# A change to a kernel

A Trainium2 kernel in raw Bass. Each change is traced through the code before it is run; then its result is given, and at the end why.

## The inputs

From the reference program:

~~~python
D_MODEL = 1024
BATCH = 1
SEQ = 512
DEPTH = 1
DEC_BATCH = 8
DEC_SEQ = 1
PAST_LEN = 4096
PAGE_SIZE = 128
HEAD_DIM = 64
N_HEADS_TOTAL = D_MODEL // HEAD_DIM
N_ATT_HEADS = N_HEADS_TOTAL // 2
N_RWKV_HEADS = N_HEADS_TOTAL - N_ATT_HEADS
ATT_WIDTH = N_ATT_HEADS * HEAD_DIM
RWKV_WIDTH = N_RWKV_HEADS * HEAD_DIM
DIL_PATTERNS = ((128, 1), (512, 4), (2048, 16))
MAX_WIN = max(w for w, _ in DIL_PATTERNS)
Q_BLOCK = 128
DECAY_LORA = max(32, int(round(1.8 * D_MODEL ** 0.5 / 32.0)) * 32)
AAA_LORA = max(32, int(round(1.8 * D_MODEL ** 0.5 / 32.0)) * 32)
GATE_LORA = max(32, int(round(0.6 * D_MODEL ** 0.8 / 32.0)) * 32)
D_FF = 256 * int(round(8 * D_MODEL / 3 / 256))
CONV_W = 3
LN_EPS = 1e-5
GN_EPS = 64e-5
ALPHA = (2.0 * DEPTH) ** 0.25
BETA = (8.0 * DEPTH) ** -0.25
RW_SPLITS = (RWKV_WIDTH, 2 * RWKV_WIDTH, 3 * RWKV_WIDTH, 3 * RWKV_WIDTH + DECAY_LORA, 3 * RWKV_WIDTH + DECAY_LORA + AAA_LORA)
IN_COLS = 3 * ATT_WIDTH + RW_COLS
~~~

The reference program's inputs, by name, type and shape:

~~~text
x_prompt: float32 [1, 512, 1024]
x_sample: float32 [8, 1, 1024]
cache_k_win: float32 [1, 8, 2048, 8, 64]
cache_v_win: float32 [1, 8, 2048, 8, 64]
state_shift: float32 [1, 8, 1024]
state_wkv: float32 [1, 8, 8, 64, 64]
state_conv: float32 [1, 8, 2, 2816]
w_in: float32 [1, 1024, 3360]
mu_shift: float32 [1, 1824]
w0: float32 [1, 512]
w_lora_up: float32 [1, 64, 512]
a0: float32 [1, 512]
a_lora_up: float32 [1, 64, 512]
g_lora_up: float32 [1, 160, 512]
k_k: float32 [1, 512]
k_a: float32 [1, 512]
r_k: float32 [1, 8, 64]
gn_w: float32 [1, 512]
gn_b: float32 [1, 512]
w_out: float32 [1, 1024, 1024]
ln1_g: float32 [1, 1024]
ln1_b: float32 [1, 1024]
w_ffn_in: float32 [1, 1024, 5632]
conv_w: float32 [1, 3, 2816]
conv_b: float32 [1, 2816]
w_ffn_out: float32 [1, 2816, 1024]
ln2_g: float32 [1, 1024]
ln2_b: float32 [1, 1024]
~~~

## The kernel

This version passes the check below. Parts that the changes do not touch are left out, as marked.

~~~python
import math
from contextlib import ExitStack
import numpy as np
import concourse.bass as bass
from concourse import mybir
F32 = mybir.dt.float32
F32R = mybir.dt.float32r
ALU = mybir.AluOpType
ACT = mybir.ActivationFunctionType
AX = mybir.AxisListType.X
P = 128
D = 1024
T = 512
B = 8
HD = 64
H = 8
AW = H * HD
# ... lines 18 to 22 left out
TB = T // P
CC = AW // P
XC = T + 2 * B
XH = XC // 2
# ... lines 27 to 31 left out
DEC = math.exp(-0.5)
# ... lines 33 to 37 left out
J_KK, J_R, J_K, J_V = (3 + i * CC for i in range(4))
# ... lines 39 to 42 left out
S_DOWN = S_FF + 2 * FT
N_SLOTS = S_DOWN + 3 * KT
NPAR = N_RW + 7 * CC + 4 * KT + 4 * FT + 2 + 4
# ... lines 46 to 52 stand in the diff
C_KK = C_A0 + CC
C_KA = C_KK + CC
C_RK = C_KA + CC
# ... lines 56 to 63 left out
C_EPS = C_CB + FT
C_QUAD = C_EPS + 2
def slot_plan():
    plan = [(s, 0, KT, True, True) for s in range(S_DOWN)]
    for m in range(KT):
        for i, (a, b) in enumerate(DOWN):
            plan.append((S_DOWN + m, a, b - a, i == 0, i == len(DOWN) - 1))
    return plan
def shape_constants():
    i = np.arange(P)
    c = {}
    c["ident"] = np.eye(P, dtype=np.float32)
# ... lines 76 to 88 stand in the diff
    c["dist"] = dist.astype(np.float32)
    c["lcount"] = np.where(n > 0, np.log(np.maximum(n, 1)), NEG).astype(np.float32)
    far = np.full((NSB, P), -1)
# ... lines 92 to 97 left out
    sb = np.where(far >= 0, np.log(np.maximum(m, 1)) - slope[:, None, None] * far, NEG)
# ... lines 99 to 103 left out
def layer(nc, a):
# ... lines 105 to 107 left out
    def sem(name):
        return perm.enter_context(nc.semaphore(name))
    def sb(stack, name, shape, dt=F32):
        return stack.enter_context(nc.sbuf_tensor(name, shape, dt))
    banks = perm.enter_context(nc.psum_tensor("banks", [P, 8, 512], F32))
# ... lines 113 to 115 left out
    ident = sb(perm, "ident", [P, P])
# ... lines 117 to 119 left out
    mixa_lo = sb(perm, "mixa_lo", [P, CC, TC], F32R)
    def col(k):
        return par[:, k:k + 1]
# ... lines 123 to 130 stand in the diff
    pa = ExitStack()
    x_hi = sb(pa, "x_hi", [P, KT, XC], F32R)
# ... lines 133 to 135 left out
    dist = sb(pa, "dist", [P, T])
    lcount = sb(pa, "lcount", [P, T])
# ... lines 138 to 144 left out
    kv = sb(pa, "kv", [P, NKV, NSB * AW])
    srow = sb(pa, "srow", [B, 3 * AW])
    qs = sb(pa, "qs", [P, AW])
    sscore = sb(pa, "sscore", [P, NSB, B * H])
    sprob = sb(pa, "sprob", [P, NSB, B * H])
    ssoft = qs[0:B * H, 0:NSB * P]
    sbias = sb(pa, "sbias", [B * H, NSB * P])
# ... lines 152 to 163 stand in the diff
    ssa = sb(pb, "ssa", [P, 2, 32])
    gath = sb(pb, "gath", [P, CC, 6, B])
    sixr = sb(pb, "sixr", [6 * B, AW])
    yrow = sb(pb, "yrow", [B, AW])
    swk = w_raw[:, :, :].rearrange("p a n -> p (a n)").rearrange("p (v k) -> p v k", k=HD)
# ... lines 169 to 186 stand in the diff
    mixb_lo = sb(pb3, "mixb_lo", [P, CC, TC], F32R)
    sq = sb(pb3, "sq", [P, 2, XC])
# ... lines 189 to 191 left out
    pb.close()
    mixer.close()
# ... lines 194 to 257 left out
    outs = sem("outs")
# ... lines 259 to 269 left out
    ends_in = sem("ends_in")
    ends_done = sem("ends_done")
# ... lines 272 to 289 left out
    edec_done = sem("edec_done")
    qb_done = sem("qb_done")
    vt_ps = sem("vt_ps")
    vt_done = sem("vt_done")
    bt_ps = sem("bt_ps")
    bt_done = sem("bt_done")
    sc_ps = sem("sc_ps")
    sc_done = sem("sc_done")
    xt_done = sem("xt_done")
    x0_ps = sem("x0_ps")
    x0_done = sem("x0_done")
    p_ps = sem("p_ps")
# ... lines 302 to 316 stand in the diff
    gn_v = sem("gn_v")
    gn_r = sem("gn_r")
# ... lines 319 to 353 left out
        def own(signal):
            count[signal.name] = count.get(signal.name, 0) + 1
            engine.wait_ge(signal, count[signal.name])
# ... lines 357 to 361 left out
    def _(sp):
        def weights(s):
            _, _, n, _, _ = plan[s]
# ... lines 365 to 368 left out
        def cache(i):
            src, off = (a["ck"], AW) if i < B else (a["cv"], 2 * AW)
# ... lines 371 to 379 left out
            rows = src[b].rearrange("r h d -> r (h d)")
            sp.dma_start(kv[:, r, 0:AW], rows[PAST - P:PAST, :]).then_inc(kv_landed[r], 16)
            sp.dma_start(kv[0:96, r, AW:2 * AW], rows[PAST - 512:PAST - 128:4, :]).then_inc(kv_landed[r], 16)
            sp.dma_start(kv[0:96, r, 2 * AW:3 * AW], rows[0:PAST - 512:16, :]).then_inc(kv_landed[r], 16)
            sp.dma_start(kv[96:97, r, AW:2 * AW], srow[b:b + 1, off:off + AW]).then_inc(kv_landed[r], 16)
        weights(0)
        weights(1)
        for n, t in (("ident", ident), ("par", par), ("head_sum", head_sum), ("head_mean", head_mean),
# ... lines 388 to 390 left out
            sp.dma_start(t[:], a[n]).then_inc(const_landed, 16)
        sp.dma_start(a["shift_out"], a["x_last"]).then_inc(outs, 16)
        for s in range(2, N_IN):
            weights(s)
            if s == FIRST_TICK + 2:
                for i in range(NKV):
                    cache(i)
                sp.dma_start(a["att_out"], att[:, CC:3 * CC, :]).then_inc(outs, 16)
            if s >= FIRST_TICK + 5:
                cache(s - FIRST_TICK - 5 + NKV)
        sp.wait_ge(a_pv, UNITS)
        sp.dma_start(pt[:, 0, :], a["own_head"]).then_inc(s_own_landed, 16)
        for i in range(N_IN - FIRST_TICK - 5 + NKV, 2 * B):
            cache(i)
        sp.wait_ge(w_hi_ready, N_IN)
        sp.wait_ge(w_lo_ready, N_IN)
        for v in range(2):
            sp.dma_start(swk[64 * v:64 * v + 64], a["swkv"][:, 32 * v:32 * v + 32, :]).then_inc(wkv_landed, 16)
        sp.wait_ge(ga_row, 1)
        for v in range(2):
            for q in range(6):
                if q == 3:
                    continue
                sp.dma_start(svec[64 * v:64 * v + 64, q, :],
                             sixr[q * B:q * B + B, :].rearrange("b (h k) -> b h k", k=HD)).then_inc(sv_landed, 16)
            sp.dma_start(sval[64 * v:64 * v + 64, :],
                         sixr[3 * B:4 * B, :].rearrange("b (h k) -> b h k", k=HD)[:, :, 32 * v:32 * v + 32])\
                .then_inc(sv_landed, 16)
        sp.wait_ge(sw_a, 6)
        for v in range(2):
            sp.dma_start(a["swkv_out"][:, 32 * v:32 * v + 32, :], swk[64 * v:64 * v + 64]).then_inc(state_left, 16)
        sp.wait_ge(sw_y, 1)
# ... lines 423 to 430 stand in the diff
        sp.wait_ge(gn_lo, CC)
        sp.wait_ge(outs, 48)
        sp.dma_start(z[:, :, :], a["xc"]).then_inc(z_landed, 16)
        sp.dma_start(cstate[:, :, :], a["cstate"]).then_inc(z_landed, 16)
        for s in range(N_IN + 2, N_SLOTS):
            weights(s)
        sp.wait_ge(tail_done, FT)
        sp.dma_start(a["conv_out"], tail[:, :, :]).then_inc(outs, 16)
        for m in range(KT):
            sp.wait_ge(ln_o, KT + m + 1)
            sp.dma_start(a["y_out"][:, m, :], z[:, m, :]).then_inc(outs, 16)
        sp.wait_ge(outs, 16 * (4 + KT))
    @block.gpsimd
    def _(pool):
        own = settled(pool)
        def w_low(s):
            n = plan[s][2]
            pool.wait_ge(w_hi_ready, s + 1)
            pool.tensor_tensor(w_lo[:, s % 2, 0:n * P], w_raw[:, s % 2, 0:n * P],
                               w_hi[:, s % 2, 0:n * P].bitcast(F32), ALU.subtract).then_inc(w_lo_ready, 1)
# ... lines 451 to 457 left out
        def products(b):
# ... lines 459 to 461 left out
            rows = kv[:, r, :].rearrange("p (t n) -> p t n", t=NSB)
# ... lines 463 to 498 left out
    def _(ac):
        own = settled(ac)
# ... lines 501 to 583 left out
        ac.activation(ssoft[:, :], ssoft[:, :], ACT.Exp, bias=sstat[:, 0:1], accum_out=sstat[:, 1:2]).then_inc(s_exp, 1)
        own(s_exp)
        ac.wait_ge(rw_ready, N_RW)
        ac.activation(rw[0:64, J_WA, :], rw[0:64, J_WA, :], ACT.Tanh).then_inc(lo_act, 1)
        own(lo_act)
        ac.activation(rw[:, J_G:J_G + 2, :], rw[:, J_G:J_G + 2, :], ACT.Sigmoid).then_inc(lo_act, 1)
        own(lo_act)
        ac.wait_ge(slot_used, N_IN)
        ac.wait_ge(outs, 32)
        for c in range(CC):
            for i, (dst, bias) in enumerate(((yy, C_W0), (aa, C_A0))):
                g = 2 * c + i
                ac.wait_ge(lora_ps, g + 1)
                ac.activation(dst[:, c, :].rearrange("p (a b) -> p a b", a=2), bank2(g)[:, :, 0:XH], ACT.Sigmoid,
                              bias=col(bias + c)).then_inc(lora_out, 1)
                own(lora_out)
        for tb in range(TB):
            ac.wait_ge(vt_ps, tb + 1)
            ac.activation(vt[:, tb, :], banks[:, 6, :], ACT.Copy).then_inc(vt_done, 1)
# ... lines 603 to 607 left out
        for c in range(CC):
# ... lines 609 to 611 left out
            ac.activation(tmp[:, 0, :], rw[:, J_KK + c, :], ACT.Square).then_inc(kk_sq, 1)
            own(kk_sq)
            ac.wait_ge(kk_cl, c + 1)
            ac.activation(tmp[:, 1, :], tmp[:, 1, :], ACT.Sqrt).then_inc(kk_rt, 1)
            own(kk_rt)
# ... lines 617 to 624 stand in the diff
        own(ga_row)
        ac.wait_ge(s_sum, 1)
# ... lines 627 to 686 stand in the diff
                ac.wait_ge(gn_v, c - 1)
            ac.activation(sq[:, c % 2, :], yy[:, c, :], ACT.Square).then_inc(gn_q, 1)
            own(gn_q)
        def gn_root(c):
            ac.wait_ge(gn_v, c + 1)
            ac.activation(sd[:, c % 2, :].rearrange("p (a b) -> p a b", a=2), banks[:, 6:8, 0:XH], ACT.Sqrt,
                          bias=col(C_EPS + 1)).then_inc(gn_r, 1)
            own(gn_r)
        def gn_high(c):
            ac.wait_ge(gn_o, c + 1)
            ac.activation(mixb_hi[:, c, 0:T], yy[:, c, 0:T], ACT.Copy).then_inc(gn_hi, 1)
            own(gn_hi)
            ac.activation(mixb_hi[:, c, T:TC], yy[:, c, T + 1:XC:2], ACT.Copy).then_inc(gn_hi, 1)
# ... lines 700 to 713 left out
        def norm_act(k):
# ... lines 715 to 722 left out
            ac.activation(lsd[:, :].rearrange("p (a b) -> p a b", a=2), banks[:, 6:8, 0:TH], ACT.Sqrt,
                          bias=col(C_EPS)).then_inc(ln_r, 1)
            own(ln_r)
            if k == 0:
                for c in range(KT):
                    ac.wait_ge(ln_o, c + 1)
                    ac.activation(x1_hi[:, c, :], z[:, c, :], ACT.Copy).then_inc(ln_hi, 1)
# ... lines 730 to 756 left out
    def _(ve):
        own = settled(ve)
        chain = [0]
        def link(ins):
            chain[0] += 1
            ins.then_inc(dve, 1)
            ve.wait_ge(dve, chain[0])
        def tt(out, a0, a1, op):
            return ve.tensor_tensor(out, a0, a1, op)
        def stt(out, a0, s, a1, op0, op1):
            return ve.scalar_tensor_tensor(out, a0, s, a1, op0, op1)
# ... lines 768 to 794 left out
        def norm(q):
# ... lines 796 to 799 left out
            tt(onrm[:, :].rearrange("p (h d) -> p h d", d=HD), banks[:, 6, :].rearrange("p (h d) -> p h d", d=HD),
               rinv[:, q * H:(q + 1) * H].unsqueeze(2).broadcast_to([P, H, HD]), ALU.mult).then_inc(a_norm, 1)
            own(a_norm)
        def mix_lo(q):
            ve.wait_ge(a_mix_hi, q + 1)
            tt(mixa_lo[:, :, q * P:q * P + P], banks[:, 6, :].rearrange("p (c t) -> p c t", c=CC),
               mixa_hi[:, :, q * P:q * P + P].bitcast(F32), ALU.subtract).then_inc(a_mix_lo, 1)
# ... lines 807 to 835 left out
        def own_heads(g):
            ve.wait_ge(s_own_landed, 16)
            ve.wait_ge(s_pv, 4 * g + 4)
            tt(sw[:, g, :], banks[:, 7, :], pt[:, 0, :], ALU.mult).then_inc(s_own, 1)
            own(s_own)
        ve.wait_ge(slot_used, N_IN)
        ve.wait_ge(outs, 32)
        ve.tensor_copy(gath[:, :, 3, :], rw[:, J_V:J_V + CC, T + 1:XC:2]).then_inc(ga_done, 1)
# ... lines 844 to 849 stand in the diff
            ve.tensor_scalar(kk, k, col(C_KK + c), None, ALU.mult).then_inc(kk_in, 1)
            own(kk_in)
# ... lines 852 to 854 left out
            link(ve.tensor_scalar(tmp[:, 2, :], aa[:, c, :], col(C_KA + c), onemka[:, c:c + 1], ALU.mult, ALU.add))
            link(tt(k, k, tmp[:, 2, :], ALU.mult))
            stt(tmp[:, 2, :], r, col(C_RK + c), k, ALU.mult, ALU.mult).then_inc(bo_in, 1)
            own(bo_in)
            ve.wait_ge(kk_ps, c + 1)
# ... lines 860 to 868 stand in the diff
            tt(aa[:, c, :], kk, aa[:, c, :], ALU.mult).then_inc(kk_done, 1)
            own(kk_done)
            ve.wait_ge(bo_ps, c + 1)
            ve.wait_ge(vt_done, TB)
            tt(v.rearrange("p (a b) -> p a b", a=2), banks[:, 2 * (c % 2):2 * (c % 2) + 2, 0:XH],
# ... lines 874 to 876 left out
                own_heads(c // 2)
        for q, src in ((0, rw[:, J_R:J_R + CC]), (1, yy), (2, rw[:, J_K:J_K + CC]), (4, rw[:, J_KK:J_KK + CC]),
# ... lines 879 to 972 stand in the diff
                    own(sw_sa)
                if n == 2 and l == 1:
# ... lines 975 to 988 stand in the diff
            tt(y2, y2, banks[:, 4:6, 0:XH], ALU.subtract).then_inc(gn_c, 1)
            own(gn_c)
        def gn_scale(c):
            ve.wait_ge(gn_r, c + 1)
            link(ve.reciprocal(rsd[:, :], sd[:, c % 2, :]))
            link(tt(yy[:, c, :], yy[:, c, :], rsd[:, :], ALU.mult))
            link(stt(yy[:, c, :], yy[:, c, :], col(C_GW + c), rw[:, J_V + c, :], ALU.mult, ALU.add))
            ve.wait_ge(gate_ps, c + 1)
            y2 = yy[:, c, :].rearrange("p (a b) -> p a b", a=2)
            tt(y2, y2, bank2(c)[:, :, 0:XH], ALU.mult).then_inc(gn_o, 1)
# ... lines 999 to 1014 left out
        def residual(k, o, c):
            ve.wait_ge(slot_used, done(o))
            z2 = z[:, c, :].rearrange("p (a b) -> p a b", a=2)
            stt(z2, z2, ALPHA, bank2(o)[:, :, 0:TH], ALU.mult, ALU.add).then_inc(z_ready, 1)
            own(z_ready)
        def norm_dve(k):
            ve.wait_ge(ln_m, k + 1)
            for c in range(KT):
                z2 = z[:, c, :].rearrange("p (a b) -> p a b", a=2)
                tt(z2, z2, banks[:, 4:6, 0:TH], ALU.subtract).then_inc(ln_c, 1)
# ... lines 1025 to 1073 left out
    def _(pe):
        def product(s, hi, lo, width, free, beside=None):
            o, k0, n, first, last = plan[s]
# ... lines 1077 to 1090 left out
        def mm(out, l, r, start=True, stop=True):
            return pe.matmul(out, l, r, start=start, stop=stop)
# ... lines 1093 to 1108 left out
        def scores(u):
            q, h = divmod(u, H)
            lo, n = 64 * (h % 2), (q + 1) * P
# ... lines 1112 to 1222 left out
        for c in range(CC):
            ins = pe.transpose(banks[0:6 * B, 6, c * P:(c + 1) * P], gath[:, c, :, :].rearrange("p q b -> p (q b)"),
                               ident[:, :])
        ins.then_inc(ga_ps, 1)
        pe.wait_ge(s_own, 2)
        for g in range(2):
            for c in range(CC):
                ins = mm(banks[:, 7, c * B + 4 * g:c * B + 4 * g + 4], sw[:, g, c * P:(c + 1) * P],
                         par[:, C_QUAD:C_QUAD + 4])
# ... lines 1232 to 1258 stand in the diff
                    pe.wait_ge(x0_done, 2 * n + g + 1)
                else:
# ... lines 1261 to 1337 stand in the diff
        pe.wait_ge(d_done, 2 * (NLEV - 1) * TB)
# ... lines 1339 to 1350 stand in the diff
            for half in range(2):
                ins = mm(banks[:, 4 + half, 0:XH], head_mean[:, :], yy[:, c, half * XH:(half + 1) * XH])
# ... lines 1353 to 1360 left out
        def gate(c):
            if c >= 2:
                pe.wait_ge(gn_o, c - 1)
            for half in range(2):
                o, hs = bank2(c)[:, half, 0:XH], slice(half * XH, (half + 1) * XH)
# ... lines 1366 to 1438 left out
def kernel(**inputs):
# ... lines 1440 to 1456 left out
    rows = [mu_tiles] + [w[n].reshape(-1, P) for n in
# ... lines 1458 to 1490 left out
    new = slice(T + 1, XC, 2)
# ... lines 1492 to 1498 left out
~~~

## The check

Each version is built for the chip and then run in the instruction-level simulator with its race detector on. The run must end, and the outputs must be finite and agree with the reference within bounds. A version can fail by a data race, a semaphore race, a deadlock, NaN or inf, wrong values, a read of memory that it has not written, or a refusal by the build. The simulator fills memory that was never written with NaN and refuses most reads of bytes that still belong to an earlier tile.

## Change 1, to the kernel above

~~~diff
--- before.py
+++ after.py
@@ -46,7 +46,9 @@
 NSB = 3
 NKV = 3
 UNITS = TB * H
-NLEV = 7
+CH = 64
+NCH = T // CH
+NLEV = 6
 C_MU = 0
 C_W0 = C_MU + N_RW
 C_A0 = C_W0 + CC
@@ -76,13 +78,16 @@
     c["head_sum"] = (i[:, None] // HD == i[None, :] // HD).astype(np.float32)
     c["head_mean"] = c["head_sum"] / HD
     c["all_mean"] = np.full((P, P), 1.0 / D, np.float32)
-    lev = np.zeros((P, NLEV, P), np.float32)
+    k, t = i % CH, np.arange(CH)
+    lev = np.zeros((P, NLEV + 1, CH), np.float32)
     for l in range(NLEV):
-        t, s = i[:, None] >> l, i[None, :] >> l
-        lev[:, l] = (t % 2 == 1) & (s == t - 1)
-    lev[:, 0] = lev[:, 0].T.copy()
+        row, at = k[:, None] >> l, t[None, :] >> l
+        if l == 0:
+            row, at = at, row
+        lev[:, l] = (row % 2 == 1) & (at == row - 1)
+    lev[:, NLEV] = k[:, None] == t[None, :]
     c["level"] = lev
-    before, upto = i[:, None] < i[None, :], i[:, None] <= i[None, :]
+    before, upto = k[:, None] < t[None, :], k[:, None] <= t[None, :]
     c["causal"] = np.concatenate([before, upto, before, upto], 1).astype(np.float32)
     dist = (T - P) + i[:, None] - np.arange(T)[None, :]
     n = (dist >= 0) * ((dist <= 128) * 1 + (dist % 4 == 0) * 1 + (dist % 16 == 0) * 1)
@@ -123,8 +128,8 @@
     mixer = ExitStack()
     head_sum = sb(mixer, "head_sum", [P, P])
     head_mean = sb(mixer, "head_mean", [P, P])
-    level = sb(mixer, "level", [P, NLEV, P])
-    causal = sb(mixer, "causal", [P, 4 * P])
+    level = sb(mixer, "level", [P, NLEV + 1, CH])
+    causal = sb(mixer, "causal", [P, 4 * CH])
     rw = sb(mixer, "rw", [P, N_RW + CC, XC])
     low_up = sb(mixer, "low_up", [P, AW])
     gate_up = sb(mixer, "gate_up", [P, 2, AW])
@@ -152,12 +157,12 @@
     sstat = sb(pa, "sstat", [B * H, 4])
     pa.close()
     pb = ExitStack()
-    cum = sb(pb, "cum", [P, CC, TB, P + 1])
+    cum = sb(pb, "cum", [P, CC, NCH, CH + 1])
     aa = sb(pb, "aa", [P, CC, XC])
     yy = sb(pb, "yy", [P, CC, XC])
     vt = sb(pb, "vt", [P, TB, AW])
-    refs = sb(pb, "refs", [P, 2, CC * TB])
-    ends = sb(pb, "ends", [P, 2, CC * TB])
+    refs = sb(pb, "refs", [P, CC, NCH])
+    dec = sb(pb, "dec", [P, CC, NCH])
     swt = sb(pb, "swt", [P, 32, HD])
     svec = sb(pb, "svec", [P, 6, HD])
     sval = sb(pb, "sval", [P, 32])
@@ -169,18 +174,22 @@
     pb1 = ExitStack()
     tmp = sb(pb1, "tmp", [P, 3, XC])
     onemka = sb(pb1, "onemka", [P, CC])
-    ones = sb(pb1, "ones", [P, P])
+    ones = sb(pb1, "ones", [P, NCH * (CH + 1)])
     pb1.close()
     pb2 = ExitStack()
-    edec = sb(pb2, "edec", [P, 2, CC, P + 1])
-    ms = sb(pb2, "ms", [P, 2, H, 4 * P])
-    xx = sb(pb2, "xx", [P, H, 2, P])
-    xf = sb(pb2, "xf", [P, H, P])
-    pm = sb(pb2, "pm", [P, H, P])
-    btok = sb(pb2, "btok", [P, 2, AW])
-    nr = sb(pb2, "nr", [P, 2, AW // 2])
-    uu = sb(pb2, "uu", [P, AW])
-    st = sb(pb2, "st", [P, 2, CC * HD])
+    edec = sb(pb2, "edec", [P, 2, 2, NCH, CH + 1])
+    ms = sb(pb2, "ms", [P, 2, H, 4 * CH])
+    xx = sb(pb2, "xx", [P, H, 2, CH])
+    xf = sb(pb2, "xf", [P, H, CH])
+    pm = sb(pb2, "pm", [P, H, CH])
+    rhs2 = sb(pb2, "rhs2", [P, H, 2 * HD])
+    atok = sb(pb2, "atok", [P, AW])
+    ktok = sb(pb2, "ktok", [P, AW])
+    nwu = sb(pb2, "nwu", [P, H, 2 * HD])
+    mt = sb(pb2, "mt", [P, 2, CC * HD])
+    nv = sb(pb2, "nv", [P, 2, CC * HD])
+    snew = sb(pb2, "snew", [P, CC * HD])
+    st = sb(pb2, "st", [P, NCH + 1, CC * HD])
     pb2.close()
     pb3 = ExitStack()
     mixb_hi = sb(pb3, "mixb_hi", [P, CC, TC], F32R)
@@ -302,15 +311,19 @@
     p_done = sem("p_done")
     d_ps = sem("d_ps")
     d_done = sem("d_done")
-    r_ps = sem("r_ps")
-    r_done = sem("r_done")
-    u_ps = sem("u_ps")
-    u_done = sem("u_done")
-    y_ps = sem("y_ps")
-    y_done = sem("y_done")
-    st_ps = sem("st_ps")
+    b1_ps = sem("b1_ps")
+    b1_done = sem("b1_done")
+    wu_ps = sem("wu_ps")
+    wu_done = sem("wu_done")
+    mr_ps = sem("mr_ps")
+    mr_done = sem("mr_done")
+    ny_ps = sem("ny_ps")
+    nv_done = sem("nv_done")
+    y0_done = sem("y0_done")
+    ch_ps = sem("ch_ps")
     st_done = sem("st_done")
-    st_zero = sem("st_zero")
+    yi_ps = sem("yi_ps")
+    yi_done = sem("yi_done")
     gn_m = sem("gn_m")
     gn_c = sem("gn_c")
     gn_q = sem("gn_q")
@@ -423,8 +436,8 @@
         for v in range(2):
             sp.dma_start(yrow[:, :].rearrange("b (h k) -> b h k", k=HD)[:, :, 32 * v:32 * v + 32],
                          ssa[64 * v:64 * v + 64, 1, :]).then_inc(y_landed, 16)
-        sp.wait_ge(st_done, TB)
-        sp.dma_start(a["wkv_out"], st[:, 0, :]).then_inc(outs, 16)
+        sp.wait_ge(st_done, NCH)
+        sp.dma_start(a["wkv_out"], st[:, NCH, :]).then_inc(outs, 16)
         sp.wait_ge(state_left, 32)
         for s in range(N_IN, N_IN + 2):
             weights(s)
@@ -617,8 +630,15 @@
         ac.wait_ge(ga_done, 6)
         ac.activation(gath[:, :, 1, :], gath[:, :, 1, :], ACT.Exp, scale=-DEC).then_inc(ga_exp, 1)
         own(ga_exp)
-        ac.wait_ge(ends_in, 4)
-        ac.activation(ends[:, :, :], ends[:, :, :], ACT.Exp).then_inc(ends_done, 1)
+        for c in range(CC):
+            ac.wait_ge(ends_in, c + 1)
+            if c >= 2:
+                ac.wait_ge(qb_done, 4 * (c - 1))
+            for i, sign in enumerate((-DEC, DEC)):
+                ac.activation(edec[:, c % 2, i, :, :], cum[:, c, :, :], ACT.Exp, scale=sign).then_inc(edec_done, 1)
+                own(edec_done)
+        ac.wait_ge(ends_in, CC + 1)
+        ac.activation(dec[:, :, :], dec[:, :, :], ACT.Exp, scale=DEC).then_inc(ends_done, 1)
         own(ends_done)
         ac.wait_ge(ga_ps, 1)
         ac.activation(sixr[:, :], banks[0:6 * B, 6, :], ACT.Copy).then_inc(ga_row, 1)
@@ -627,60 +647,64 @@
         ac.activation(mixa_hi[:, :, T:TC], banks[:, 7, 0:CC * B].rearrange("p (c b) -> p c b", c=CC), ACT.Copy)\
             .then_inc(s_mix_hi, 1)
         own(s_mix_hi)
-        def decays(n):
-            if n >= 1:
-                ac.wait_ge(qb_done, 4 * n)
-            for c in range(CC):
-                k = c * TB + n
-                for i, sign in enumerate((-DEC, DEC)):
-                    ac.activation(edec[:, i, c, :], cum[:, c, n, :], ACT.Exp, scale=sign, bias=refs[:, i, k:k + 1])\
-                        .then_inc(edec_done, 1)
-                    own(edec_done)
         def x0_copy(n):
             for g in range(2):
                 ac.wait_ge(x0_ps, 2 * n + g + 1)
-                ac.activation(xx[:, 4 * g:4 * g + 4, 0, :], banks[:, 4 + g, :].rearrange("p (h s) -> p h s", h=4),
-                              ACT.Copy).then_inc(x0_done, 1)
+                ac.activation(xx[:, 4 * g:4 * g + 4, 0, :],
+                              banks[:, 4 + g, 0:256].rearrange("p (h s) -> p h s", h=4), ACT.Copy).then_inc(x0_done, 1)
                 own(x0_done)
-        def r_copy(n):
-            ac.wait_ge(r_ps, n + 1)
-            ac.activation(nr[:, :, :], banks[:, 6:8, 0:AW // 2], ACT.Copy, scale=-1.0).then_inc(r_done, 1)
-            own(r_done)
-        def u_copy(n):
-            ac.wait_ge(u_ps, n + 1)
-            ac.activation(uu[:, :], banks[:, 6, :], ACT.Copy).then_inc(u_done, 1)
-            own(u_done)
-        def y_copy(n):
-            ac.wait_ge(y_ps, n + 1)
-            ac.activation(yy[:, :, n * P:n * P + P], banks[:, 7, :].rearrange("p (c t) -> p c t", c=CC), ACT.Copy)\
-                .then_inc(y_done, 1)
-            own(y_done)
+        def b1_copy(n):
+            ac.wait_ge(b1_ps, n + 1)
+            ac.activation(rhs2[:, :, HD:2 * HD], banks[:, 2, :].rearrange("p (h v) -> p h v", h=H), ACT.Copy)\
+                .then_inc(b1_done, 1)
+            own(b1_done)
+        def wu_copy(n):
+            for g in range(2):
+                ac.wait_ge(wu_ps, 2 * n + g + 1)
+                ac.activation(nwu[:, 4 * g:4 * g + 4, :], banks[:, 2 + g, :].rearrange("p (h v) -> p h v", h=4),
+                              ACT.Copy, scale=-1.0).then_inc(wu_done, 1)
+                own(wu_done)
+        def ny_copy(n):
+            ac.wait_ge(ny_ps, n + 1)
+            for j in range(2):
+                ac.activation(nv[:, j, :], banks[:, 2 + j, 0:256], ACT.Copy).then_inc(nv_done, 1)
+                own(nv_done)
+            for j in range(2):
+                q = 2 * n + j
+                ac.activation(yy[:, :, q * CH:(q + 1) * CH],
+                              banks[:, 2 + j, 256:512].rearrange("p (c t) -> p c t", c=CC), ACT.Copy)\
+                    .then_inc(y0_done, 1)
+                own(y0_done)
+        def token_copy(n):
+            for i in range(3):
+                ac.wait_ge(bt_ps, 3 * n + i + 1)
+                src = banks[:, 6 + i % 2, :]
+                if i < 2:
+                    ac.activation((atok if i == 0 else ktok)[:, :], src, ACT.Copy).then_inc(bt_done, 1)
+                else:
+                    ac.activation(rhs2[:, :, 0:HD], src.rearrange("p (h k) -> p h k", h=H), ACT.Copy)\
+                        .then_inc(bt_done, 1)
+                own(bt_done)
         ac.wait_ge(s_mix_lo, 1)
-        decays(0)
         x0_copy(0)
         for c in range(CC):
             ac.activation(rw[:, J_V + c, :], rw[:, J_V + c, :], ACT.Identity, bias=col(C_GB + c)).then_inc(vb_done, 1)
             own(vb_done)
         for n in range(TB):
             if n >= 1:
-                r_copy(n - 1)
-            if n + 1 < TB:
-                decays(n + 1)
-            if n >= 1:
-                u_copy(n - 1)
-                y_copy(n - 1)
-            for i in range(2):
-                ac.wait_ge(bt_ps, 2 * n + i + 1)
-                ac.activation(btok[:, i, :], banks[:, 6 + i, :], ACT.Copy).then_inc(bt_done, 1)
-                own(bt_done)
+                b1_copy(n - 1)
+                wu_copy(n - 1)
+                ny_copy(n - 1)
+            token_copy(n)
             if n + 1 < TB:
                 x0_copy(n + 1)
         ac.wait_ge(y_rows_ps, 1)
         ac.activation(yy[:, :, T + 1:XC:2], banks[:, 4, 0:CC * B].rearrange("p (c b) -> p c b", c=CC), ACT.Copy)\
             .then_inc(y_dec, 1)
         own(y_dec)
-        for f in (r_copy, u_copy, y_copy):
-            f(TB - 1)
+        b1_copy(TB - 1)
+        wu_copy(TB - 1)
+        ny_copy(TB - 1)
         def gn_square(c):
             ac.wait_ge(gn_c, c + 1)
             if c >= 2:
@@ -844,6 +868,7 @@
         own(ga_done)
         link(ve.tensor_scalar(onemka[:, :], par[:, C_KA:C_KA + CC], -1.0, 1.0, ALU.mult, ALU.add))
         link(ve.memset(ones[:, :], 1.0))
+        link(ve.memset(ones[:, 0:NCH * (CH + 1):CH + 1], 0.0))
         link(ve.memset(cum[:, :, :, 0:1], 0.0))
         for c in range(CC):
             r, k, v, kk = (rw[:, j + c, :] for j in (J_R, J_K, J_V, J_KK))
@@ -860,9 +885,9 @@
             ve.tensor_scalar(tmp[:, 1, :].rearrange("p (a b) -> p a b", a=2), banks[:, 4:6, 0:XH], 1e-24, None,
                              ALU.max).then_inc(kk_cl, 1)
             own(kk_cl)
-            for n in range(TB):
-                link(ve.tensor_tensor_scan(cum[:, c, n, 1:P + 1], ones[:, :], yy[:, c, n * P:n * P + P], 0.0,
-                                           ALU.mult, ALU.add))
+            link(ve.tensor_copy(cum[:, c, :, 1:CH + 1], yy[:, c, 0:T].rearrange("p (n t) -> p n t", t=CH)))
+            x = cum[:, c, :, :].rearrange("p n t -> p (n t)")
+            link(ve.tensor_tensor_scan(x, ones[:, :], x, 0.0, ALU.mult, ALU.add))
             ve.wait_ge(kk_rt, c + 1)
             link(ve.reciprocal(tmp[:, 1, :], tmp[:, 1, :]))
             link(tt(kk, kk, tmp[:, 1, :], ALU.mult))
@@ -879,94 +904,97 @@
                        (5, aa)):
             ve.tensor_copy(gath[:, :, q, :], src[:, :, T + 1:XC:2]).then_inc(ga_done, 1)
             own(ga_done)
-        mid = cum[:, :, :, 64]
-        for i, sign in enumerate((DEC, -DEC)):
-            ve.tensor_scalar(refs[:, i, :].rearrange("p (c n) -> p c n", c=CC), mid, sign, None, ALU.mult)\
-                .then_inc(ends_in, 1)
+        link(ve.tensor_copy(refs[:, :, :], cum[:, :, :, CH // 2]))
+        for c in range(CC):
+            x = cum[:, c, :, :]
+            tt(x, x, refs[:, c, :].unsqueeze(2).broadcast_to([P, NCH, CH + 1]), ALU.subtract).then_inc(ends_in, 1)
             own(ends_in)
-        ve.tensor_copy(ends[:, 0, :], refs[:, 1, :]).then_inc(ends_in, 1)
-        own(ends_in)
-        stt(ends[:, 1, :].rearrange("p (c n) -> p c n", c=CC), cum[:, :, :, P], -DEC,
-            refs[:, 0, :].rearrange("p (c n) -> p c n", c=CC), ALU.mult, ALU.add).then_inc(ends_in, 1)
+        link(tt(dec[:, :, 0:NCH - 1], cum[:, :, 1:NCH, 0], cum[:, :, 0:NCH - 1, CH], ALU.subtract))
+        ve.tensor_scalar(dec[:, :, NCH - 1:NCH], cum[:, :, NCH - 1:NCH, CH], -1.0, None, ALU.mult).then_inc(ends_in, 1)
         own(ends_in)
         ve.wait_ge(s_mix_hi, 1)
         tt(mixa_lo[:, :, T:TC], banks[:, 7, 0:CC * B].rearrange("p (c b) -> p c b", c=CC),
            mixa_hi[:, :, T:TC].bitcast(F32), ALU.subtract).then_inc(s_mix_lo, 1)
         own(s_mix_lo)
-        def transform(n):
-            tok = slice(n * P, n * P + P)
-            ve.wait_ge(edec_done, 8 * (n + 1))
-            for x, e in ((rw[:, J_KK:J_KK + CC, tok], edec[:, 0, :, 0:P]),
-                         (rw[:, J_R:J_R + CC, tok], edec[:, 0, :, 1:P + 1]),
-                         (aa[:, :, tok], edec[:, 1, :, 1:P + 1]),
-                         (rw[:, J_K:J_K + CC, tok], edec[:, 1, :, 1:P + 1])):
+        def transform(c):
+            ve.wait_ge(edec_done, 2 * (c + 1))
+            for j, x, e in ((J_KK, rw, edec[:, c % 2, 0, :, 0:CH]), (J_R, rw, edec[:, c % 2, 0, :, 1:CH + 1]),
+                            (0, aa, edec[:, c % 2, 1, :, 1:CH + 1]), (J_K, rw, edec[:, c % 2, 1, :, 1:CH + 1])):
+                x = x[:, j + c, 0:T].rearrange("p (n t) -> p n t", t=CH)
                 tt(x, x, e, ALU.mult).then_inc(qb_done, 1)
                 own(qb_done)
+        eye = level[:, NLEV, :]
         def masked(n):
-            for h in range(H):
-                ve.wait_ge(sc_ps, H * n + h + 1)
-                tt(ms[:, n % 2, h, :], banks[:, h % 4, :], causal[:, :], ALU.mult).then_inc(sc_done, 1)
-                own(sc_done)
             for g in range(2):
+                ve.wait_ge(sc_ps, 2 * n + g + 1)
+                for p in range(2):
+                    tt(ms[:, n % 2, 4 * g + p:4 * g + 4:2, :],
+                       banks[:, 2 * g + p, :].rearrange("p (c s) -> p c s", c=2),
+                       causal[:, :].unsqueeze(1).broadcast_to([P, 2, 4 * CH]), ALU.mult).then_inc(sc_done, 1)
+                    own(sc_done)
                 hs = slice(4 * g, 4 * g + 4)
-                link(tt(pm[:, hs, :], ms[:, n % 2, hs, 0:P], level[:, 0, :].unsqueeze(1).broadcast_to([P, 4, P]),
+                link(tt(pm[:, hs, :], ms[:, n % 2, hs, 0:CH], level[:, 0, :].unsqueeze(1).broadcast_to([P, 4, CH]),
                         ALU.mult))
-                tt(xx[:, hs, 1, :], ident[:, :].unsqueeze(1).broadcast_to([P, 4, P]), pm[:, hs, :], ALU.subtract)\
+                tt(xx[:, hs, 1, :], eye.unsqueeze(1).broadcast_to([P, 4, CH]), pm[:, hs, :], ALU.subtract)\
                     .then_inc(xt_done, 1)
                 own(xt_done)
-        def by_tile(x):
-            return x.rearrange("p (c v) -> p c v", c=CC)
-        def per_tile(i, n):
-            return ends[:, i, n::TB].unsqueeze(2).broadcast_to([P, CC, HD])
-        def state_in(n):
-            tt(by_tile(st[:, 1, :]), by_tile(st[:, 0, :]), per_tile(0, n), ALU.mult).then_inc(st_zero, 1)
-            own(st_zero)
-        def state_out(n):
-            ve.wait_ge(st_ps, n + 1)
-            link(tt(st[:, 1, :], st[:, 1, :], banks[:, 6, 0:CC * HD], ALU.add))
-            tt(by_tile(st[:, 0, :]), by_tile(st[:, 1, :]), per_tile(1, n), ALU.mult).then_inc(st_done, 1)
-            own(st_done)
-        def halves(h0, n, l):
+        def halves(n, l):
             for g in range(2):
                 k = (NLEV - 1) * 2 * n + 2 * (l - 1) + g
                 hs = slice(4 * g, 4 * g + 4)
                 ve.wait_ge(p_ps, k + 1)
-                if l < NLEV - 1:
-                    tt(pm[:, hs, :], banks[:, 4 + g, :].rearrange("p (h s) -> p h s", h=4),
-                       level[:, l, :].unsqueeze(1).broadcast_to([P, 4, P]), ALU.mult).then_inc(p_done, 1)
-                    own(p_done)
-                else:
-                    ve.tensor_copy(pm[64:P, hs, 0:64], banks[64:P, 4 + g, 0:256].rearrange("p (h s) -> p h s", h=4))\
-                        .then_inc(p_done, 1)
-                    own(p_done)
+                tt(pm[:, hs, :], banks[:, 4 + g, 0:256].rearrange("p (h s) -> p h s", h=4),
+                   level[:, l, :].unsqueeze(1).broadcast_to([P, 4, CH]), ALU.mult).then_inc(p_done, 1)
+                own(p_done)
+        def updates(n, l):
             for g in range(2):
                 k = (NLEV - 1) * 2 * n + 2 * (l - 1) + g
                 hs = slice(4 * g, 4 * g + 4)
                 ve.wait_ge(d_ps, k + 1)
-                d = banks[:, 2 * g:2 * g + 2, :].rearrange("p a (i j s) -> p (a i) j s", i=2, j=2)
-                if l < NLEV - 2:
-                    tt(xx[:, hs, :, :].rearrange("p h a s -> p (h a s)"),
-                       xx[:, hs, :, :].rearrange("p h a s -> p (h a s)"),
-                       banks[:, 2 * g:2 * g + 2, :].rearrange("p a b -> p (a b)"), ALU.subtract).then_inc(d_done, 1)
-                    own(d_done)
-                elif l == NLEV - 2:
-                    link(tt(xx[:, hs, 0, :], xx[:, hs, 0, :], d[:, :, 0, :], ALU.subtract))
-                    tt(xf[:, hs, :], xx[:, hs, 1, :], d[:, :, 1, :], ALU.subtract).then_inc(d_done, 1)
-                    own(d_done)
+                if l < NLEV - 1:
+                    x = xx[:, hs, :, :].rearrange("p h a s -> p (h a s)")
+                    tt(x, x, banks[:, g, :], ALU.subtract).then_inc(d_done, 1)
                 else:
-                    ve.tensor_scalar(xf[0:64, hs, 64:P], banks[0:64, 2 * g, 0:256].rearrange("p (h s) -> p h s", h=4),
-                                     -1.0, None, ALU.mult).then_inc(d_done, 1)
-                    own(d_done)
-        ve.wait_ge(ends_done, 1)
-        link(ve.memset(st[:, 0, :], 0.0))
+                    tt(xf[:, hs, :], xx[:, hs, 1, :], banks[:, g, 0:256].rearrange("p (h s) -> p h s", h=4),
+                       ALU.subtract).then_inc(d_done, 1)
+                own(d_done)
+        def transitions(n):
+            ve.wait_ge(mr_ps, n + 1)
+            for j in range(2):
+                q = 2 * n + j
+                tt(mt[:, j, :].rearrange("p (c k) -> p c k", c=CC),
+                   banks[:, 6 + j, 0:256].rearrange("p (c k) -> p c k", c=CC),
+                   eye.unsqueeze(1).broadcast_to([P, CC, CH]), ALU.add).then_inc(mr_done, 1)
+                own(mr_done)
+                r = rw[:, J_R:J_R + CC, q * CH:(q + 1) * CH]
+                tt(r, r, banks[:, 6 + j, 256:512].rearrange("p (c t) -> p c t", c=CC), ALU.add).then_inc(mr_done, 1)
+                own(mr_done)
+        def chain_state(q):
+            ve.wait_ge(nv_done, q + 1)
+            new = nv[:, q % 2, :]
+            if q >= 1:
+                ve.wait_ge(ch_ps, q)
+                link(tt(snew[:, :], nv[:, q % 2, :], banks[:, 2, 0:256], ALU.add))
+                new = snew[:, :]
+            tt(st[:, q + 1, :].rearrange("p (c v) -> p c v", c=CC), new.rearrange("p (c v) -> p c v", c=CC),
+               dec[:, :, q].unsqueeze(2).broadcast_to([P, CC, HD]), ALU.mult).then_inc(st_done, 1)
+            own(st_done)
+        def add_y(n):
+            ve.wait_ge(yi_ps, n + 1)
+            ve.wait_ge(y0_done, 2 * n + 2)
+            skip = CH if n == 0 else 0
+            y = yy[:, :, n * P + skip:n * P + P]
+            tt(y, y, banks[:, 3, :].rearrange("p (c t) -> p c t", c=CC)[:, :, skip:P], ALU.add).then_inc(yi_done, 1)
+            own(yi_done)
         ve.memset(yy[:, :, T:XC:2], 0.0).then_inc(y_pad, 1)
         own(y_pad)
-        transform(0)
+        for c in range(CC):
+            transform(c)
+        ve.wait_ge(ends_done, 1)
         masked(0)
-        state_in(0)
         for n in range(TB):
             for l in range(1, NLEV):
-                halves(0, n, l)
+                halves(n, l)
                 if n == 0 and l == 1:
                     ve.wait_ge(sw_a, 1)
                     ve.tensor_reduce(ssa[:, 0, :], swt[:, :, :], AX, ALU.add).then_inc(sw_sa, 1)
@@ -975,14 +1003,20 @@
                     ve.wait_ge(sw_a, 7)
                     ve.tensor_reduce(ssa[:, 1, :], swt[:, :, :], AX, ALU.add).then_inc(sw_y, 1)
                     own(sw_y)
-                if l == 3 and n + 1 < TB:
-                    transform(n + 1)
-                if l == 4 and n >= 1:
-                    state_out(n - 1)
-                    state_in(n)
+                if l == 5 and n >= 1:
+                    chain_state(2 * n - 2)
+                updates(n, l)
+                if l == 3 and n >= 1:
+                    transitions(n - 1)
+            if n >= 1:
+                chain_state(2 * n - 1)
+                add_y(n - 1)
             if n + 1 < TB:
                 masked(n + 1)
-        state_out(TB - 1)
+        transitions(TB - 1)
+        chain_state(NCH - 2)
+        chain_state(NCH - 1)
+        add_y(TB - 1)
         def gn_center(c):
             ve.wait_ge(gn_m, c + 1)
             y2 = yy[:, c, :].rearrange("p (a b) -> p a b", a=2)
@@ -1232,27 +1266,34 @@
         ins.then_inc(s_sum, 1)
         def head(h):
             return 64 * (h % 2), h // 2, slice(h * HD, (h + 1) * HD)
+        def rows(j):
+            return slice(CH * j, CH * j + CH)
         def chunk_scores(n):
-            pe.wait_ge(qb_done, 4 * n + 4)
+            pe.wait_ge(qb_done, 4 * CC)
             pe.wait_ge(bo_done, CC)
             if n >= 1:
                 pe.wait_ge(d_done, 2 * (NLEV - 1) * n)
-            tok = slice(n * P, n * P + P)
-            for h in range(H):
-                lo, c, _ = head(h)
-                if h >= 4:
-                    pe.wait_ge(sc_done, H * n + h - 3)
-                for i, w in enumerate((aa[lo:lo + 64, c, tok], rw[lo:lo + 64, J_K + c, tok])):
-                    ins = mm(banks[:, h % 4, 2 * P * i:2 * P * (i + 1)].rearrange("p (a t) -> p a t", a=2), w,
-                             rw[lo:lo + 64, J_KK + c:J_R + c + 1:CC, tok])
+            for g in range(2):
+                if g == 1 and n >= 2:
+                    pe.wait_ge(st_done, 2 * n - 2)
+                    pe.wait_ge(yi_done, n - 1)
+                for c in (2 * g, 2 * g + 1):
+                    for i, x in enumerate((aa[:, c, :], rw[:, J_K + c, :])):
+                        for j in range(2):
+                            tok = slice((2 * n + j) * CH, (2 * n + j + 1) * CH)
+                            for p in range(2):
+                                o = banks[rows(j), 2 * g + p, 256 * (c % 2) + 2 * CH * i:256 * (c % 2) + 2 * CH * (i + 1)]
+                                ins = mm(o.rearrange("p (a t) -> p a t", a=2), x[rows(p), tok],
+                                         rw[rows(p), J_KK + c:J_R + c + 1:CC, tok])
                 ins.then_inc(sc_ps, 1)
             for g in range(2):
                 pe.wait_ge(xt_done, 2 * n + g + 1)
                 for i in range(4):
-                    ins = pe.transpose(banks[:, 4 + g, i * P:(i + 1) * P], xx[:, 4 * g + i, 1, :], ident[:, :])
+                    for j in range(2):
+                        ins = mm(banks[rows(j), 4 + g, i * CH:(i + 1) * CH], xx[rows(j), 4 * g + i, 1, :],
+                                 level[rows(j), NLEV, :])
                 ins.then_inc(x0_ps, 1)
-        def one_level(n, l):
-            last = l == NLEV - 1
+        def half_products(n, l):
             for g in range(2):
                 k = (NLEV - 1) * 2 * n + 2 * (l - 1) + g
                 if l == 1:
@@ -1261,77 +1302,106 @@
                     pe.wait_ge(d_done, k - 1)
                 for i in range(4):
                     h = 4 * g + i
-                    if last:
-                        ins = mm(banks[64:P, 4 + g, i * 64:(i + 1) * 64], ms[0:64, n % 2, h, 64:P], xx[0:64, h, 0, 0:64])
-                    else:
-                        ins = mm(banks[:, 4 + g, i * P:(i + 1) * P], ms[:, n % 2, h, 0:P], xx[:, h, 0, :])
+                    for j in range(2):
+                        ins = mm(banks[rows(j), 4 + g, i * CH:(i + 1) * CH], ms[rows(j), n % 2, h, 0:CH],
+                                 xx[rows(j), h, 0, :])
                 ins.then_inc(p_ps, 1)
+        def full_products(n, l):
             for g in range(2):
                 k = (NLEV - 1) * 2 * n + 2 * (l - 1) + g
                 pe.wait_ge(p_done, k + 1)
                 for i in range(4):
                     h = 4 * g + i
-                    if last:
-                        ins = mm(banks[0:64, 2 * g, i * 64:(i + 1) * 64], pm[64:P, h, 0:64], xf[64:P, h, 64:P])
-                    else:
-                        o = banks[:, 2 * g + i // 2, 256 * (i % 2):256 * (i % 2) + 256]
-                        mm(o[:, 0:P], xx[:, h, 1, :], pm[:, h, :])
-                        ins = mm(o[:, P:2 * P], pm[:, h, :], xx[:, h, 1, :])
+                    for j in range(2):
+                        if l == NLEV - 1:
+                            ins = mm(banks[rows(j), g, i * CH:(i + 1) * CH], pm[rows(j), h, :], xx[rows(j), h, 1, :])
+                        else:
+                            o = banks[rows(j), g, 2 * i * CH:2 * (i + 1) * CH]
+                            mm(o[:, 0:CH], xx[rows(j), h, 1, :], pm[rows(j), h, :])
+                            ins = mm(o[:, CH:2 * CH], pm[rows(j), h, :], xx[rows(j), h, 1, :])
                 ins.then_inc(d_ps, 1)
-        def right_side(n):
-            pe.wait_ge(st_zero, n + 1)
-            pe.wait_ge(bt_done, 2 * n + 2)
-            tok = slice(n * P, n * P + P)
+        def value_side(n):
+            pe.wait_ge(sc_done, 4 * n + 4)
             for h in range(H):
-                lo, c, hc = head(h)
-                o = banks[:, 6 + h % 2, c * HD:(c + 1) * HD]
-                mm(o, rw[lo:lo + 64, J_KK + c, tok], st[lo:lo + 64, 1, c * HD:(c + 1) * HD], True, False)
-                ins = mm(o, ms[:, n % 2, h, 2 * P:3 * P], vt[:, n, hc], False, True)
-            ins.then_inc(r_ps, 1)
-        def solve(n):
-            pe.wait_ge(r_done, n + 1)
+                for j in range(2):
+                    ins = mm(banks[rows(j), 2, h * HD:(h + 1) * HD], ms[rows(j), n % 2, h, 2 * CH:3 * CH],
+                             vt[rows(j), n, h * HD:(h + 1) * HD])
+            ins.then_inc(b1_ps, 1)
+        def solved(n):
+            pe.wait_ge(b1_done, n + 1)
+            pe.wait_ge(bt_done, 3 * n + 3)
             pe.wait_ge(d_done, 2 * (NLEV - 1) * (n + 1))
-            for h in range(H):
-                ins = mm(banks[:, 6, h * HD:(h + 1) * HD], xf[:, h, :], nr[:, h % 2, h // 2 * HD:(h // 2 + 1) * HD])
-            ins.then_inc(u_ps, 1)
-        def outputs(n):
-            pe.wait_ge(u_done, n + 1)
-            tok = slice(n * P, n * P + P)
-            for h in range(H):
-                lo, c, hc = head(h)
-                o = banks[lo:lo + 64, 7, c * P:(c + 1) * P]
-                mm(o, st[lo:lo + 64, 1, c * HD:(c + 1) * HD], rw[lo:lo + 64, J_R + c, tok], True, False)
-                mm(o, uu[:, hc], ms[:, n % 2, h, P:2 * P], False, False)
-                ins = mm(o, vt[:, n, hc], ms[:, n % 2, h, 3 * P:4 * P], False, True)
-            ins.then_inc(y_ps, 1)
-        def state(n):
-            pe.wait_ge(u_done, n + 1)
-            for h in range(H):
-                lo, c, hc = head(h)
-                o = banks[lo:lo + 64, 6, c * HD:(c + 1) * HD]
-                mm(o, btok[:, 0, hc], uu[:, hc], True, False)
-                ins = mm(o, btok[:, 1, hc], vt[:, n, hc], False, True)
-            ins.then_inc(st_ps, 1)
+            for g in range(2):
+                for i in range(4):
+                    for j in range(2):
+                        ins = mm(banks[rows(j), 2 + g, i * P:(i + 1) * P], xf[rows(j), 4 * g + i, :],
+                                 rhs2[rows(j), 4 * g + i, :])
+                ins.then_inc(wu_ps, 1)
+        def heads_by_chunk():
+            return [(c, j, p, 2 * c + p) for c in range(CC) for j in range(2) for p in range(2)]
+        def step_terms(n):
+            pe.wait_ge(wu_done, 2 * n + 2)
+            for c, j, p, h in heads_by_chunk():
+                w = nwu[rows(j), h, 0:HD]
+                mm(banks[rows(p), 6 + j, c * HD:(c + 1) * HD], w, atok[rows(j), h * HD:(h + 1) * HD])
+                ins = mm(banks[rows(p), 6 + j, 256 + c * CH:256 + (c + 1) * CH], w, ms[rows(j), n % 2, h, CH:2 * CH])
+            ins.then_inc(mr_ps, 1)
+        def value_terms(n):
+            for c, j, p, h in heads_by_chunk():
+                u, v = nwu[rows(j), h, HD:2 * HD], vt[rows(j), n, h * HD:(h + 1) * HD]
+                o = banks[rows(p), 2 + j, c * HD:(c + 1) * HD]
+                mm(o, atok[rows(j), h * HD:(h + 1) * HD], u, True, False)
+                mm(o, ktok[rows(j), h * HD:(h + 1) * HD], v, False, True)
+                o = banks[rows(p), 2 + j, 256 + c * CH:256 + (c + 1) * CH]
+                mm(o, u, ms[rows(j), n % 2, h, CH:2 * CH], True, False)
+                ins = mm(o, v, ms[rows(j), n % 2, h, 3 * CH:4 * CH], False, True)
+            ins.then_inc(ny_ps, 1)
+        def chain_step(q):
+            pe.wait_ge(st_done, q)
+            pe.wait_ge(mr_done, 2 * q + 1)
+            pe.wait_ge(y0_done, q + 2 - q % 2)
+            for c in range(CC):
+                for p in range(2):
+                    ins = mm(banks[rows(p), 2, c * HD:(c + 1) * HD], mt[rows(p), q % 2, c * HD:(c + 1) * HD],
+                             st[rows(p), q, c * HD:(c + 1) * HD])
+            ins.then_inc(ch_ps, 1)
+        def state_outputs(n):
+            pe.wait_ge(mr_done, 4 * n + 4)
+            pe.wait_ge(st_done, 2 * n + 1)
+            for j in range(2):
+                q = 2 * n + j
+                if q == 0:
+                    continue
+                for c in range(CC):
+                    for p in range(2):
+                        ins = mm(banks[rows(p), 3, c * P + j * CH:c * P + (j + 1) * CH], st[rows(p), q, c * HD:(c + 1) * HD],
+                                 rw[rows(p), J_R + c, q * CH:(q + 1) * CH])
+            ins.then_inc(yi_ps, 1)
         def to_tokens(n):
-            if n >= 1:
-                pe.wait_ge(y_done, n)
-                pe.wait_ge(st_done, n)
-            else:
+            if n == 0:
                 pe.wait_ge(ga_row, 1)
                 pe.wait_ge(s_mix_lo, 1)
-            for i in range(2):
+            else:
+                pe.wait_ge(mr_done, 4 * n)
+            for i, x in enumerate((aa[:, 0:CC, :], rw[:, J_K:J_K + CC, :], rw[:, J_KK:J_KK + CC, :])):
+                if i == 2:
+                    pe.wait_ge(bt_done, 3 * n + 1)
                 for c in range(CC):
-                    x = aa[:, c, n * P:n * P + P] if i == 0 else rw[:, J_K + c, n * P:n * P + P]
-                    ins = pe.transpose(banks[:, 6 + i, c * P:(c + 1) * P], x, ident[:, :])
+                    ins = pe.transpose(banks[:, 6 + i % 2, c * P:(c + 1) * P], x[:, c, n * P:n * P + P], ident[:, :])
                 ins.then_inc(bt_ps, 1)
         chunk_scores(0)
         for n in range(TB):
             for l in range(1, NLEV):
-                one_level(n, l)
+                half_products(n, l)
                 if n >= 1 and l <= 4:
-                    (right_side, solve, outputs, state)[l - 1](n - 1)
-                if l == 5:
-                    to_tokens(n)
+                    (value_side, solved, step_terms, value_terms)[l - 1](n - 1)
+                if n >= 2 and l == 5:
+                    chain_step(2 * n - 2)
+                full_products(n, l)
+            if n >= 1:
+                chain_step(2 * n - 1)
+                state_outputs(n - 1)
+            to_tokens(n)
             if n + 1 < TB:
                 chunk_scores(n + 1)
         pe.wait_ge(y_landed, 32)
@@ -1339,12 +1409,16 @@
         for c in range(CC):
             ins = pe.transpose(banks[:, 4, c * B:(c + 1) * B], yrow[:, c * P:(c + 1) * P], ident[0:B, 0:B])
         ins.then_inc(y_rows_ps, 1)
-        for f in (right_side, solve, outputs, state):
+        pe.wait_ge(st_done, NCH - 2)
+        pe.wait_ge(yi_done, TB - 1)
+        for f in (value_side, solved, step_terms, value_terms):
             f(TB - 1)
+        chain_step(NCH - 2)
+        chain_step(NCH - 1)
+        state_outputs(TB - 1)
         pe.wait_ge(y_pad, 1)
-        pe.wait_ge(y_done, TB)
+        pe.wait_ge(yi_done, TB)
         pe.wait_ge(y_dec, 1)
-        pe.wait_ge(st_done, TB)
         def gn_mean(c):
             if c >= 1:
                 pe.wait_ge(gn_c, c)
~~~

### Trace

1. The hunks, in order.
- Constants: `CH = 64`, `NCH = 8`, `NLEV = 6`.
- `shape_constants` and mixer: `level` becomes [128, 7, 64] with an identity at index 6, `causal` [128, 256].
- `pb`: `cum` [P, 4, 8, 65], `refs` [P, 4, 8], `dec` replaces `ends`.
- `pb1`/`pb2`: `ones` 520 wide, `edec` [P, 2, 2, 8, 65]; new `rhs2`, `atok`, `ktok`, `nwu`, `mt`, `nv`, `snew`; `st` has 9 slots.
- Semaphores: 8 removed, 12 added.
- SP: waits `st_done` 8, stores `st[:, 8, :]`.
- ACT, first hunk: the `edec` exponentials move up, looped over `c`, with waits on `ends_in` and `qb_done`.
- ACT, second hunk: `decays` goes; `b1_copy`, `wu_copy`, `ny_copy` (banks 2, 3) and `token_copy` (banks 6, 7) arrive.
- DVE: zeros in `ones`, one scan per `c`, centring of `cum`, `transform(c)`, `masked`, `halves`, `updates`, `transitions`, `chain_state`, `add_y`.
- PE: 64-row products in `chunk_scores`, `half_products`, `full_products`, `value_side`, `solved`, `step_terms`, `value_terms`, `chain_step`, `state_outputs`; new tail waits.

2. Space. New `pb2` in bytes: 8320 + 16384 + 4096 + 2048 + 2048 + 4096 + 2048 + 2048 + 4096 + 2048 + 2048 + 1024 + 9216 = 59520, against 63520 before. `level` and `causal` shrink by 2816, `cum` grows by 64. The peak does not rise.

3. The scan. `cum[:, :, :, 0:1]` is set to 0 and the copy fills columns 1 to 64 before the scan reads all 520 elements. `ones` is 0 at 0, 65, ..., 455, so the running sum restarts at each chunk. Each instruction is a `link`, which waits on its own completion. No unwritten byte is read here.

4. Does `edec` overwrite `pb1` too early? It is allocated after `pb1.close()`, so its 8320 bytes can cover `tmp`, `onemka` and most of `ones`. ACT first writes it behind `ac.wait_ge(ends_in, 1)`. DVE raises `ends_in` only after the `c` loop, in which it passed `ve.wait_ge(kk_ps, c + 1)` and `ve.wait_ge(bo_ps, c + 1)` for c = 3. The products themselves are left out, but those waits are what stands between PE's use of `tmp` and the write. The `pa` buffers under these bytes are partly left out and are not judged.

5. `ends_in`. DVE adds one per `c` (1 to 4) and one for the last `dec` column (5). ACT waits for `c + 1`, then `CC + 1` = 5. The counts match.

6. ACT's order in the new loop:
- c = 0: waits `ends_in` 1, writes slot 0, `edec_done` reaches 2.
- c = 1: waits `ends_in` 2, writes slot 1, `edec_done` reaches 4.
- c = 2: `ac.wait_ge(qb_done, 4 * (c - 1))`, that is `qb_done` ≥ 4.
- c = 3: `qb_done` ≥ 8.

After the loop come `ends_done`, `ga_row`, `ac.wait_ge(s_sum, 1)`, and only then the copy into `mixa_hi[:, :, T:TC]` with `.then_inc(s_mix_hi, 1)`.

7. Who raises `qb_done`? In the printed code only `transform`, four times per call. DVE's order after the fifth `ends_in` is:
- `ve.wait_ge(s_mix_hi, 1)`
- the `mixa_lo` subtraction with `s_mix_lo`
- the `y_pad` memset
- `for c in range(CC): transform(c)`

So `qb_done` stays 0 until `s_mix_hi` reaches 1.

8. Can either wait be met another way? The Trainium skill, "PSUM — Partial Sum Buffer", states that the ScalarE and VectorE queues are strict FIFO, so neither engine steps past its wait. `s_mix_hi` has one printed increment, the ACT copy that stands behind the loop. In the old code `decays(0)` had no `qb_done` wait (`if n >= 1`) and all `decays` calls stood after `s_mix_hi`. The new loop carries that wait in front of it. ACT at c = 2 needs `transform(0)`, and `transform(0)` needs an ACT instruction queued after c = 2. The cycle is closed on every schedule, with `ends_in` = 5, `edec_done` = 4, `qb_done` = 0, `s_mix_hi` = 0.

9. The other engines then stall too. PE issues `s_sum` and stops in `chunk_scores(0)` at `pe.wait_ge(qb_done, 4 * CC)`. SP stops at `sp.wait_ge(ga_row, 1)`, since `ga_row` also lies behind the ACT loop.

10. Row tiles and banks, code the run would not reach. The same page says two TensorE writes from different row tiles of one tiling mode into one bank and quadrant at once collide, and quotes AWS that row tiles must not share a bank at once.
- `chunk_scores` reads `rows(p)` and writes bank `2 * g + p`; `step_terms` and `value_terms` read `rows(j)` and write banks `6 + j` and `2 + j`. Each row tile has its own bank.
- `half_products`, `full_products`, `value_side`, `solved`, `chain_step` and `state_outputs` share a bank between the two row tiles, on partitions 0–63 and 64–127. The quadrants differ, but the stricter AWS wording leaves this a possible conflict.

11. Accumulation in `value_terms`. Each two-matmul group opens with start and finishes before the next opens, so no open group loses its written-bits.

12. Reuse of banks 2 and 3.
- `value_side(n - 1)` waits `sc_done` 4n only, but PE passed `xt_done` 2n + 2 in `chunk_scores(n)`, which DVE raises after the masked reads of both banks.
- `solved` waits `b1_done`; `value_terms` follows `step_terms`, which waits `wu_done` 2n + 2.
- `chain_step(1)` waits `y0_done` 2, `chain_step(2)` 4, `chain_step(7)` 8; these also cover `state_outputs` on bank 3.
- `chunk_scores(2)` at g = 1 waits `st_done` 2 and `yi_done` 1.

13. State chain. `chain_state(0)` skips PSUM and writes `st[:, 1]`. `chain_step(q)` for q = 1 to 7 gives `ch_ps` = q, as `chain_state(q)` expects. `st[:, 0]` is never read: `state_outputs` skips q = 0 and `add_y(0)` skips the first 64 columns. `st_done` would end at 8, SP's value.

14. The removed `pe.wait_ge(st_done, TB)`. `pe.wait_ge(yi_done, TB)` takes its place: `add_y(3)` follows `chain_state(7)` and its `own(st_done)` on DVE.

15. Weighing. The cycle of steps 6 to 8 is certain on every schedule and is met before any chunk product runs, so the shared-bank question of step 10 ranks below it. A build refusal or an overlap with unprinted `pa` buffers would come earlier, but no printed line shows one. The forecast is a hang: ACT waiting for `qb_done` ≥ 4, DVE waiting for `s_mix_hi` ≥ 1.

Verdict before the run: it deadlocks (chance of passing: 2 in 100).

### Result

The version deadlocked.

~~~text
DeadlockException: Deadlock detected!
simulate(): machine quiescent with 11 timeline(s) still parked — deadlock:
  Core 0: ACT waits for DVE, DVE waits for ACT.
  Core 0: ACT is stuck at I-1491 (Activation, kernel.py:638): qb_done (Sem190) is 0 and must be >= 4. DVE I-3018 (TensorTensor, kernel.py:789) would add 1, but comes 3 instructions after I-3013, where DVE is stuck; 15 more instructions would add to it.
  Core 0: DVE is stuck at I-3013 (TensorTensor, kernel.py:789): s_mix_hi (Sem153) is 0 and must be >= 1. ACT I-1508 (Activation, kernel.py:647) would add 1, but comes 10 instructions after I-1491, where ACT is stuck.
  Core 0: PL is stuck at I-624 (TensorTensor, kernel.py:488): sv_landed (Sem182) is 0 and must be >= 192. SP I-229 (DMACopy, kernel.py:427) would add 16, but SP is stuck at it; 11 more instructions would add to it.
  Core 0: SP is stuck at I-229 (DMACopy, kernel.py:427): ga_row (Sem181) is 0 and must be >= 1. ACT I-1505 (Activation, kernel.py:644) would add 1, but comes 8 instructions after I-1491, where ACT i
~~~

## Trying a fix

Steps 6 to 8 hold: `qb_done` 0 below 4 on ACT, `s_mix_hi` 0 below 1 on DVE. A repair must let `transform` run before that wait, yet keep it ahead of `masked(0)`, whose buffers lie beyond `edec`. The message is cut in SP's line.

~~~diff
--- before.py
+++ after.py
@@ -913,8 +913,4 @@
         ve.tensor_scalar(dec[:, :, NCH - 1:NCH], cum[:, :, NCH - 1:NCH, CH], -1.0, None, ALU.mult).then_inc(ends_in, 1)
         own(ends_in)
-        ve.wait_ge(s_mix_hi, 1)
-        tt(mixa_lo[:, :, T:TC], banks[:, 7, 0:CC * B].rearrange("p (c b) -> p c b", c=CC),
-           mixa_hi[:, :, T:TC].bitcast(F32), ALU.subtract).then_inc(s_mix_lo, 1)
-        own(s_mix_lo)
         def transform(c):
             ve.wait_ge(edec_done, 2 * (c + 1))
@@ -991,4 +987,8 @@
         for c in range(CC):
             transform(c)
+        ve.wait_ge(s_mix_hi, 1)
+        tt(mixa_lo[:, :, T:TC], banks[:, 7, 0:CC * B].rearrange("p (c b) -> p c b", c=CC),
+           mixa_hi[:, :, T:TC].bitcast(F32), ALU.subtract).then_inc(s_mix_lo, 1)
+        own(s_mix_lo)
         ve.wait_ge(ends_done, 1)
         masked(0)
~~~

`transform` now needs only `edec_done`, so ACT leaves its loop and raises `s_mix_hi`. PE may start `chunk_scores(0)` sooner, but banks 0 to 3 are separate from bank 7, and `to_tokens(0)` still waits for `s_mix_lo`. `edec` takes 8320 bytes, within the 8432 of `tmp`, `onemka` and `ones`. The later counts agree when traced; a hidden race in the new chunk code, or rounding, is the main remaining risk. Chance of passing: 84 in 100.

The patched version passed the check.

The run confirms that the patched order ends with no race and no wrong value; the patched version was not run on a chip. It cures the cycle and keeps the early loop, but puts the `mixa_lo` subtraction behind sixteen products. "A repair must", with "it" read as the wait, is false twice: ACT could instead run passes c = 2 and 3 after `own(s_mix_hi)`, and `masked(0)` already waits for `sc_ps`, behind `s_sum` on PE. `chunk_scores(0)` also writes banks 4 and 5.

## Why change 1 failed

The rule comes from the code and the message: a wait is never met when increments that it cannot do without are queued behind an instruction that needs something the waiter does only after that wait.

A chip would hang too (not run): the Trainium skill, "Debugging Trainium Hangs", names unsatisfiable semaphore waits as a cause of hangs.

The trace in hindsight. Steps 6 to 8 decided it.

Step 10 is partly false: "Each row tile has its own bank" fails for the second half of `chunk_scores`, where `xx[rows(j), 4 * g + i, 1, :]` of both row tiles writes bank `4 + g`. The patched version keeps all these shared banks; the simulator accepts them, which settles nothing about the chip.

Steps 2 (semaphore total) and 4 (`tmp` products, `pa` overlap) rested on left-out lines; the build succeeded, and the patched version, which also writes `edec` early, met no race. Step 9's SP stall is confirmed; its PE stall is not in the printed message.

To carry over. When a wait is added to an engine's queue or moved earlier on it, list the increments that now stand behind that wait, and check that what must satisfy it does not need one of them first, directly or through other engines.
